# A change to a kernel

A Trainium2 kernel in Tile. Each change is traced through the code before it is run; then its result is given, and at the end why.

## The inputs

From the reference program:

~~~python
D_MODEL = 1024
BATCH = 1
SEQ = 256
DEPTH = 2
GRID_W = 64
CTX_LEN = 256
RET_HEADS = 4
RET_DK = 128
RET_DV = 128
RET_CHUNK = 128
NA_HEADS = 8
NA_DH = 64
NA_WIN_R = 8
NA_WIN_C = 16
NA_QB = NA_WIN_C
NA_KBW = 2 * NA_WIN_C
POOL_SIZES = (2, 4, 8, 16)
POOL_GROUP = D_MODEL // len(POOL_SIZES)
MOE_GROUPS = 4
MOE_PER_GROUP = 8
MOE_EXPERTS = MOE_GROUPS * MOE_PER_GROUP
MOE_HIDDEN = D_MODEL // 2
MOE_TOPK = 2
ROPE_BASE = 10000.0
LN_EPS = 1e-5
N_MOD = 6
DEEPNORM_ALPHA = (2 * DEPTH) ** 0.25
DEEPNORM_BETA = (8 * DEPTH) ** -0.25
RET_QKW = RET_HEADS * RET_DK
RET_VW = RET_HEADS * RET_DV
NA_W = NA_HEADS * NA_DH
MIX_W = RET_VW + NA_W
OFF_RK = 0
OFF_RV = OFF_RK + RET_QKW
OFF_NK = OFF_RV + RET_VW
OFF_NV = OFF_NK + NA_W
KV_COLS = OFF_NV + NA_W
OFF_RQ = KV_COLS
OFF_RG = OFF_RQ + RET_QKW
OFF_NQ = OFF_RG + RET_VW
IN_COLS = OFF_NQ + NA_W
kernel_name = 'hybrid_retention_natten_pool_hmoe_dit'
_drawn_inputs = setup_inputs
def setup_inputs(seed: int = 0) -> dict:
    key = jax.random.key(seed)
    ks = jax.random.split(key, 21)
    f32 = jnp.float32
    def nrm(k, shape, scale):
        return jax.random.normal(k, shape, f32) * scale
    n_ab = (DEPTH + 1) // 2
    n_pool = DEPTH // 2
    base_log_decay = -(5.0 + jnp.arange(RET_HEADS, dtype=f32)) * jnp.log(2.0)
    return {
        'x': nrm(ks[0], (BATCH, SEQ, D_MODEL), 1.0),
        'c': nrm(ks[1], (BATCH, D_MODEL), 1.0),
        'ctx': nrm(ks[2], (BATCH, CTX_LEN, D_MODEL), 1.0),
        'c_ctx': nrm(ks[3], (D_MODEL,), 1.0),
        'w_mod': nrm(ks[4], (DEPTH, D_MODEL, N_MOD * D_MODEL), 0.5 * D_MODEL ** -0.5),
        'b_mod': nrm(ks[5], (DEPTH, N_MOD * D_MODEL), 0.02),
        'ln_g': 1.0 + nrm(ks[6], (DEPTH, 2, D_MODEL), 0.02),
        'ln_b': nrm(ks[7], (DEPTH, 2, D_MODEL), 0.02),
        'ab_w_in': nrm(ks[8], (n_ab, D_MODEL, IN_COLS), D_MODEL ** -0.5),
        'ab_w_out': nrm(ks[9], (n_ab, MIX_W, D_MODEL), DEEPNORM_BETA * MIX_W ** -0.5),
        'ab_log_decay': base_log_decay + nrm(ks[10], (n_ab, 2, RET_HEADS), 0.05),
        'ab_rpb': nrm(ks[11], (n_ab, NA_HEADS, 2 * NA_WIN_R - 1, 2 * NA_WIN_C - 1), 0.1),
        'pool_w': nrm(ks[12], (n_pool, len(POOL_SIZES), POOL_GROUP, POOL_GROUP), DEEPNORM_BETA * POOL_GROUP ** -0.5),
        'pool_scale': 1.0 + nrm(ks[13], (n_pool, D_MODEL), 0.1),
        'moe_w_r1': nrm(ks[14], (DEPTH, D_MODEL, MOE_GROUPS), D_MODEL ** -0.5),
        'moe_b_r1': nrm(ks[15], (DEPTH, MOE_GROUPS), 0.01),
        'moe_w_r2': nrm(ks[16], (DEPTH, MOE_GROUPS, D_MODEL, MOE_PER_GROUP), D_MODEL ** -0.5),
        'moe_b_r2': nrm(ks[17], (DEPTH, MOE_GROUPS, MOE_PER_GROUP), 0.01),
        'moe_w_gate': nrm(ks[18], (DEPTH, MOE_EXPERTS, D_MODEL, MOE_HIDDEN), D_MODEL ** -0.5),
        'moe_w_up': nrm(ks[19], (DEPTH, MOE_EXPERTS, D_MODEL, MOE_HIDDEN), D_MODEL ** -0.5),
        'moe_w_down': nrm(ks[20], (DEPTH, MOE_EXPERTS, MOE_HIDDEN, D_MODEL), DEEPNORM_BETA * MOE_HIDDEN ** -0.5),
    }
def setup_inputs(seed=0):
    import zlib
    import numpy as np
    out = dict(_drawn_inputs(seed))
    spreads = {}
    factors = {'ctx': 2.889,
     'b_mod': 4.933,
     'ab_log_decay': 24.008,
     'ab_rpb': 64.0,
     'pool_scale': 5.708,
     'moe_b_r1': 200.0,
     'moe_b_r2': 47.877}
    for name, (base, spread) in spreads.items():
        noise = np.random.default_rng([zlib.crc32(name.encode()), seed]).standard_normal(out[name].shape)
        drawn = base * np.exp(spread * noise) if base else spread * noise
        out[name] = jnp.asarray(drawn.astype(out[name].dtype))
    for name, factor in factors.items():
        out[name] = (out[name] * factor).astype(out[name].dtype)
    return out
~~~

## The kernel

This version passes the check below. Parts that the changes do not touch are left out, as marked.

~~~python
import math
from contextlib import ExitStack
import numpy as np
import concourse.bass as bass
import concourse.tile as tile
from concourse import mybir
from concourse._compat import with_exitstack
F32 = mybir.dt.float32
I32 = mybir.dt.int32
F32R = mybir.dt.float32r
AF = mybir.ActivationFunctionType
ALU = mybir.AluOpType
AX = mybir.AxisListType
PSUM = bass.MemoryType.PSUM
P = 128
SEQ = 256
D = 1024
NJ = 8
GRID_W = 64
HR = 4
HN = 8
EPS = 1e-5
ALPHA = (2 * 2) ** 0.25
NE = 32
NSTATIC = 3
BIG = 16384.0
ROT = 4
NB = 136
NSLOT = 9
MSB = 2
C_ID, C_COS, C_SIN, C_U, C_IOTA, C_KROW, C_KCOL, C_LT4, C_LT8, C_CAP, C_END = (
    0, 128, 256, 384, 512, 768, 800, 802, 818, 882, 914)
PIECES = [1, 1, 1, 3, 2, 2, 2, 2, 2] + [1] * 23
# ... lines 34 to 48 left out
    key = (31 - e) + np.where(e < NSTATIC, (NSTATIC - e) * BIG, 0)
    k[:, C_KROW:C_KROW + NE] = key[None]
    k[:NE, C_KCOL] = key
    k[:NE, C_KCOL + 1] = e
    k[:, C_LT4:C_LT4 + 16] = (np.arange(4)[None, :] < np.arange(4)[:, None]).reshape(-1)[None]
    k[:, C_LT8:C_LT8 + 64] = (np.arange(8)[None, :] < np.arange(8)[:, None]).reshape(-1)[None]
    k[:, C_CAP:C_CAP + NE] = 32.0 * np.array(PIECES, np.float32)[None]
    band = np.zeros((SEQ, 4, SEQ), np.float32)
    pos = np.arange(SEQ)
    for gi, w in enumerate((2, 4, 8, 16)):
        lo = np.clip(pos - w // 2, 0, SEQ)
        hi = np.clip(pos + (w - w // 2), 0, SEQ)
        kk = np.arange(SEQ)[:, None]
        band[:, gi] = ((kk >= lo[None]) & (kk < hi[None])) / (hi - lo).astype(np.float32)[None]
        band[pos, gi, pos] -= 1.0
    band = band.reshape(2, P, 4, SEQ)
    band = np.stack([band[0, :, :, 0:NB], band[1, :, :, SEQ - NB:]], axis=1)
    band = np.ascontiguousarray(band)
    return k, band
def lay_bias(rpb):
    rpb = np.asarray(rpb)[0]
    out = np.full((2, GRID_W, HN, 6, GRID_W), -1e30, np.float32)
    qc = np.arange(GRID_W)
    ws = np.clip(qc - 8, 0, GRID_W - 16)
    for q in range(GRID_W):
        kc = np.arange(ws[q], ws[q] + 16)
        for r2 in range(2):
            for d in range(6):
                out[r2, q, :, d, kc] = rpb[:, d - 2 - r2 + 7, kc - q + 15].T
    out = out.reshape(P, HN // 2, 12, GRID_W)
    return np.concatenate([out, np.zeros((P, HN // 2, 4, GRID_W), np.float32)], axis=2)
@with_exitstack
def kern(ctx: ExitStack, tc: tile.TileContext, x, c, cx, c_ctx, w_mod, b_mod, ln, w_in, w_out,
         log_decay, bias, pool_w, pool_scale, wr, br, w_gate, w_up, w_down, consts, band, out):
    nc = tc.nc
    V, S, G, T = nc.vector, nc.scalar, nc.gpsimd, nc.tensor
    keep = ctx.enter_context(tc.tile_pool(name="keep", bufs=1))
    mrp = ctx.enter_context(tc.tile_pool(name="mrp", bufs=2))
    bigp = ctx.enter_context(tc.tile_pool(name="big", bufs=NSLOT))
    ring = ctx.enter_context(tc.tile_pool(name="ring", bufs=4))
    dpool = ctx.enter_context(tc.tile_pool(name="dscr", bufs=1, space=bass.MemoryType.DRAM))
    kc = keep.tile([P, C_END], F32, name="kc")
    h = keep.tile([P, 2, D], F32, name="h")
    tp = keep.tile([P, 2, NJ, P], F32, name="tp")
    one1 = keep.tile([P, 1], F32, name="one1")
    ones = one1.to_broadcast([P, P])
    scc = keep.tile([P, 2, NJ], F32, name="scc")
    rows = keep.tile([P, D], F32, name="rows")
    zb = keep.tile([P, 2], mybir.dt.bfloat16, name="zb")
    bm = keep.tile([96, P], F32, name="bm")
    mods = dpool.tile([2, 6 * D], F32, name="mods")
    fus = dpool.tile([4, 2, D], F32, name="fus")
    ident = kc[:, C_ID:C_ID + P]
    umat = kc[:, C_U:C_U + P]
    iota = kc[:, C_IOTA:C_IOTA + 256]
    def big_tile(name, dt=F32):
        return bigp.tile([P, 4096], dt, tag="big", name=name)
    def bc():
        return ring.tile([P, D], F32, tag="bc", name="bc")
    nrow = [0]
    def row_load(src):
        n = src.shape[0]
        r = -(-nrow[0] // n) * n % 4
        nrow[0] = r + n
        G.dma_start(out=rows.rearrange("(g r) n -> g r n", r=32)[r:r + n, 0, :], in_=src)
        return range(r, r + n)
    def row_cast(rs):
        ts = []
        for r in rs:
            t = bc()
            G.partition_broadcast(t, rows[32 * r:32 * r + 1, :], channels=P)
            ts.append(t)
        return ts
    def bvec(src):
        return row_cast(row_load(src))
    def mod_bc(L, m):
        return bvec(mods[L:L + 1, m * D:(m + 1) * D])[0]
    wrt = keep.tile([P, NJ, 36], F32, name="wrt")
    brt = keep.tile([36, 1], F32, name="brt")
    def router_weights(L):
        G.dma_start(out=wrt, in_=wr[L])
        G.dma_start(out=brt, in_=br[L].rearrange("(p n) -> p n", n=1))
    def mod_load(w, L, m, half):
        src = w_mod[L, :, m * D + half * 512:m * D + half * 512 + 512].rearrange("(p j) n -> p j n", j=NJ)
        if len(w) == 1:
            nc.sync.dma_start(out=w[0].rearrange("p (j n) -> p j n", j=NJ), in_=src)
        else:
            for k in range(2):
                nc.sync.dma_start(out=w[k].rearrange("p (j n) -> p j n", j=4), in_=src[:, 4 * k:4 * k + 4])
    def mod_piece(pp, w, L, m, half, col=None, cs=None, summed=False):
        lo = m * D + half * 512
        wj = w if summed else [v[:, 512 * j:512 * j + 512] for v in w for j in range(NJ // len(w))]
        r = 4 * (12 * L + 2 * m + half)
        pm = pp.tile([P, 512], F32, tag="ps", name="pm")
        for g in range(4):
            T.matmul(pm[32 * g:32 * g + 32, 0:P], ident[0:96, r + g:r + g + 1].to_broadcast([96, 32]), bm, start=True, stop=False)
        for j in range(len(wj)):
            cj = ones[:, 0:32] if summed else scc[:, 0, j:j + 1].to_broadcast([P, 32]) if col is None else cs[:, j, :]
            for g in range(4):
                T.matmul(pm[32 * g:32 * g + 32, 0:P], cj, wj[j][:, g * P:g * P + P], start=False, stop=j == len(wj) - 1)
        mr = mrp.tile([P, P], F32, tag="mr", name="mr")
        if m in (1, 4):
            V.tensor_scalar(out=mr, in0=pm[:, 0:P], scalar1=1.0, scalar2=None, op0=ALU.add)
        else:
            V.tensor_copy(mr, pm[:, 0:P])
        if col is not None:
            pt = pp.tile([P, 512], F32, tag="ps", name="pt")
            T.transpose(pt[:, 0:P], mr, ident)
            V.tensor_copy(col[:, :, 4 * half:4 * half + 4], pt[:, 0:P].rearrange("p (g s r) -> p s g r", g=4, s=2)[:, :, :, 0])
        else:
            G.dma_start(out=mods[L, lo:lo + 512].rearrange("(g n) -> g n", g=4), in_=mr.rearrange("(g r) n -> g r n", r=32)[:, 0, :])
    def fuse(f, i, L, which, m):
        f = f[0:8, 0:512].rearrange("p (k n) -> p k n", k=4)
        G.dma_start(out=f[:, 0:2, :], in_=ln[L, which].rearrange("k (a b) -> a k b", a=8))
        G.dma_start(out=f[:, 2:4, :], in_=mods[L if which == 0 else L + 1, m * D:(m + 2) * D].rearrange("(k a b) -> a k b", k=2, a=8))
        G.tensor_mul(f[:, 0, :], f[:, 0, :], f[:, 3, :])
        G.tensor_mul(f[:, 1, :], f[:, 1, :], f[:, 3, :])
        G.tensor_add(f[:, 1, :], f[:, 1, :], f[:, 2, :])
        G.dma_start(out=fus[i].rearrange("k (a b) -> a k b", a=8), in_=f[:, 0:2, :])
    def layer_norm(z, g, b, dst, xn=True, done=None, rest=None):
        def as_z(ap, z):
            return ap.rearrange("p (a n) -> p a n", a=2) if len(z.shape) == 3 else ap
        st = keep.tile([P, 2, 2, 6], F32, tag="lnst", name="lnst")
        mv = keep.tile([P, 2, 2], F32, tag="lnmv", name="lnmv")
        rs = keep.tile([P, 2, 2], F32, tag="lnrs", name="lnrs")
        zz = {}
        def stats(tt):
            zz[tt] = [z(tt, hf) for hf in range(2)]
            for hf in range(2):
                V.bn_stats(out=st[:, tt, hf, :], in_=zz[tt][hf])
        for tt in range(2):
            if tt not in zz:
                stats(tt)
            if rest and not tt:
                stats(1)
            zs = zz[tt]
            V.bn_aggr(out=mv[:, tt, :], in_=st[:, tt, :, :].rearrange("p a b -> p (a b)"))
            r0, r1 = rs[:, tt, 0:1], rs[:, tt, 1:2]
            V.tensor_scalar(out=r0, in0=mv[:, tt, 1:2], scalar1=EPS, scalar2=None, op0=ALU.add)
            V.reciprocal(r0, r0)
            S.activation(r0, r0, AF.Sqrt)
            for hf in range(2):
                sl = slice(hf * 512, hf * 512 + 512)
                o, cut = dst(tt, hf)
                z_ = zs[hf]
# ... lines 194 to 199 left out
            for hf in range(0 if rest else 2):
                sl = slice(hf * 512, hf * 512 + 512)
                o, cut = dst(tt, hf)
                V.scalar_tensor_tensor(out=o, in0=o, scalar=r0, in1=cut(b[:, sl]), op0=ALU.mult, op1=ALU.add)
# ... lines 204 to 210 left out
    def add_h(y, gate=None):
        def z(tt, hf):
            sl = slice(hf * 512, hf * 512 + 512)
            zh, yv = h[:, tt, sl], y[tt, hf]
            if gate is not None:
                V.tensor_mul(yv, yv, gate[:, sl])
            if len(yv.shape) == 3:
                z3 = zh.rearrange("p (a n) -> p a n", a=2)
                V.scalar_tensor_tensor(out=z3, in0=z3, scalar=ALPHA, in1=yv, op0=ALU.mult, op1=ALU.add)
            else:
                V.scalar_tensor_tensor(out=zh, in0=zh, scalar=ALPHA, in1=yv, op0=ALU.mult, op1=ALU.add)
            return zh
        return z
    def finish_h(L, which, rs=None, w=1024):
        g, b = row_cast(row_load(ln[L, which]) if rs is None else rs)
        def step(f, t, tt, sl):
            f(h[:, tt, sl], h[:, tt, sl], t[:, sl])
        return [lambda f=f, t=t, tt=tt, n=n: step(f, t, tt, slice(n, n + w))
                for tt in range(2) for f, t in ((V.tensor_mul, g), (V.tensor_add, b)) for n in range(0, D, w)]
    def perm_dst(tt, hf):
        return tp[:, tt, :, 64 * hf:64 * hf + 64].rearrange("p j a -> p a j"), lambda v: v.rearrange("p (a j) -> p a j", j=NJ)
    def flat(tt, hf):
        return tp[:, tt, 4 * hf:4 * hf + 4, :].rearrange("p j a -> p (j a)"), lambda v: v
    def flat_h(tt, hf):
        return h[:, tt, hf * 512:hf * 512 + 512], lambda v: v
# ... lines 236 to 240 left out
    def slot_at(k):
        if k not in slots:
            slots[k] = big_tile("slot")
        return slots[k]
    def slot():
        nslot[0] += 1
        return slot_at((nslot[0] - 1) % NSLOT)
    def expert_parts(eid, cond=None):
        kw = {} if cond is None else {"cond": cond}
        views = []
        def gu(hf):
            wv = slot().rearrange("p (m j n) -> p m j n", m=2, j=4)
            for m, src in ((0, wgf), (1, wuf)):
                s = src[bass.ds(eid, 1)].rearrange("o (p j) n -> p (o j) n", j=NJ)[:, 4 * hf:4 * hf + 4, :]
                nc.sync.dma_start(out=wv[:, m, :, :], in_=s, **kw)
            views.append(wv)
        def dn():
            wv = slot().rearrange("p (g n) -> p g n", g=4)
            nc.sync.dma_start(out=wv, in_=wdf[bass.ds(eid, 1)].rearrange("o (g p) n -> p (o g) n", p=P), **kw)
            views.append(wv)
        return [lambda: gu(0), lambda: gu(1), dn], views
    pre_parts, pre = [], []
    for e in range(NSTATIC):
        p_, v_ = expert_parts(e)
        pre_parts += p_
        pre.append(v_)
    with ExitStack() as ax:
        at = ax.enter_context(tc.tile_pool(name="att", bufs=1))
        wk = ax.enter_context(tc.tile_pool(name="attw", bufs=2))
        pp = ax.enter_context(tc.tile_pool(name="attps", bufs=8, space=PSUM))
        def ps():
            return pp.tile([P, 512], F32, tag="ps", name="ps")
        hhi, hlo = [big_tile(f"h{i}", F32R).rearrange("p (j n) -> p j n", j=NJ) for i in range(2)]
        whi, wlo = [big_tile(f"w{i}", F32R).rearrange("p (k n) -> p k n", k=2) for i in range(2)]
        sta = [big_tile(f"sta{i}") for i in range(2)]
        unit = [t[:, 2048 * k:2048 * k + 2048] for t in sta for k in range(2)]
        bk, bv_, bq = [big_tile(f"b{i}") for i in range(3)]
        rkT = bk[:, 0:2048].rearrange("p (h n) -> p h n", h=HR)
        nkT = bk[:, 2048:4096].rearrange("p (h n) -> p h n", h=4)
        nv = bv_[:, 0:2048].rearrange("p (t n) -> p t n", t=4)
        rv = bv_[:, 2048:4096].rearrange("p (t n) -> p t n", t=4)
        hx = bv_[:, 2048:4096].rearrange("p (t n) -> p t n", t=2)
        rqT = bq[:, 0:1024].rearrange("p (h n) -> p h n", h=HR)
        nqT = bq[:, 1024:2048].rearrange("p (h n) -> p h n", h=4)
        pTt = [bq[:, 2048 + 1024 * i:3072 + 1024 * i].rearrange("p (k n) -> p k n", k=4) for i in range(2)]
        cs = bq[:, 2048:2304].rearrange("p (j r) -> p j r", j=NJ)
        hraw = [t.rearrange("p (j n) -> p j n", j=NJ) for t in (bv_[:, 0:2048], bk[:, 2048:4096])]
        yT = tp.rearrange("p t j a -> p (t j a)").rearrange("p (j n) -> p j n", j=NJ)
        dd = tp.rearrange("p t j a -> p (t j a)").rearrange("p (k t n) -> p k t n", k=4, t=2)
        cc = at.tile([P, 2, NJ], F32, name="cc")
        nc.sync.dma_start(out=cc[:, 0, :], in_=c[0].rearrange("(p j) -> p j", j=NJ))
        nc.sync.dma_start(out=cc[:, 1, :], in_=c_ctx.rearrange("(p j) -> p j", j=NJ))
        ld = at.tile([P, 8], F32, name="ld")
        S.dma_start(out=ld, in_=log_decay[0].rearrange("a b -> (a b)").unsqueeze(0).partition_broadcast(P))
        S.dma_start(out=bm, in_=b_mod.rearrange("l (a b) -> (l a) b", b=P))
        V.memset(one1, 1.0)
        V.memset(zb, 0.0)
        side = []
        def pump(n):
            for _ in range(n):
                if side:
                    side.pop(0)()
        def split(raw, k):
            for i in range(2):
                sl = slice(1024 * i, 1024 * i + 1024)
                S.copy(whi[:, k, sl], raw[:, sl])
                V.tensor_sub(wlo[:, k, sl], raw[:, sl], whi[:, k, sl].bitcast(F32))
        def three(out_, a, b, start, stop):
            n = len(a)
            ps_ = [(0, 0), (1, 0), (0, 1)]
            for i, (k, l) in enumerate(ps_):
                for j in range(n):
                    T.matmul(out_, a[j][k], b[j][l], start=start and i == 0 and j == 0, stop=stop and i == 2 and j == n - 1)
        def tok(tt):
            def mm(p, k, w):
                three(p, [[v[:, 4 * k + j, tt * P:tt * P + P] for v in (hhi, hlo)] for j in range(4)],
                      [[v[:, j, :] for v in w] for j in range(4)], k == 0, k == 1)
            return mm
        def feat(f, n):
            def mm(p, k, w):
                three(p[:, 0:n], [[v[:, j, f * P:f * P + P] for v in w] for j in range(4)],
                      [[v[:, 4 * k + j, 0:n] for v in (hhi, hlo)] for j in range(4)], k == 0, k == 1)
            return mm
        def turn(src, dst, lo, scale):
            def fin():
                pt = ps()
                for hh in range(HR):
                    T.transpose(pt[:, hh * P:hh * P + P], src[:, hh, :], ident)
                S.mul(dst[:, :, lo:lo + P], pt.rearrange("p (h n) -> p h n", h=HR), scale)
            side.append(fin)
        def rope(p, tt, dst, scale):
            p = p.rearrange("p (h d) -> p h d", h=HR)
            co = kc[:, C_COS + 64 * tt:C_COS + 64 * tt + 64].unsqueeze(1).to_broadcast([P, HR, 64])
            si = kc[:, C_SIN + 64 * tt:C_SIN + 64 * tt + 64].unsqueeze(1).to_broadcast([P, HR, 64])
            rt = bc()
            o = rt[:, 0:512].rearrange("p (h d) -> p h d", h=HR)
            a = rt[:, 512:768].rearrange("p (h d) -> p h d", h=HR)
            b = rt[:, 768:1024].rearrange("p (h d) -> p h d", h=HR)
            V.tensor_mul(o[:, :, 0:64], p[:, :, 0:64], co)
            V.tensor_mul(a, p[:, :, 64:128], si)
            V.tensor_mul(o[:, :, 64:128], p[:, :, 64:128], co)
            V.tensor_mul(b, p[:, :, 0:64], si)
            G.tensor_sub(o[:, :, 0:64], o[:, :, 0:64], a)
            G.tensor_add(o[:, :, 64:128], o[:, :, 64:128], b)
            turn(o, dst, tt * P, scale)
        def rk_out(i, p):
            if i < 2:
                rope(p, i, rkT, 1.0)
            else:
                rt = bc()[:, 0:512]
                S.copy(rt, p)
                turn(rt.rearrange("p (h d) -> p h d", h=HR), rkT, i * P, 1.0)
# ... lines 353 to 363 left out
        def na_scores(f, qt):
            if qt == 0:
                bxs[f] = wk.tile([P, 16, GRID_W], F32, tag="bx", name="bx")
                G.dma_start(out=bxs[f], in_=bias[:, f])
            pr = [ps(), ps()]
            for e in range(2):
                T.matmul(pr[e], nqT[64 * e:64 * e + 64, f, qt * P:qt * P + P], nkT[64 * e:64 * e + 64, f, :], start=True, stop=True)
            for e in range(2):
                s = wk.tile([P, 512], F32, tag="nas", name="nas", bufs=4)
                mx = wk.tile([P, 4], F32, tag="namx", name="namx", bufs=4)
                bf = bxs[f].rearrange("p a b -> p (a b)")
                o = (6 * e + 2 - 2 * qt) * GRID_W
                step = 12 * GRID_W - o
                bv = bf[:, o:o + 256].unsqueeze(1).to_broadcast([P, 2, 256])
                ap_ = [list(a_) for a_ in bv.ap]
                ap_[1][0] = step
# ... lines 380 to 386 left out
        def na_trans(f, qt):
            for e in range(2):
                s = soft.pop((f, qt, e))
                pt = ps()
                for k in range(4):
                    T.transpose(pt[:, k * P:k * P + P], s[:, k * P:k * P + P], ident)
                S.copy(pTt[e][:, :, qt * P:qt * P + P], pt.rearrange("p (k n) -> p k n", k=4))
        def na_out(f):
            po = ps()
            for k in range(4):
                for e in range(2):
                    hd = 2 * f + e
                    T.matmul(po[64 * e:64 * e + 64, 0:256], nv[:, k, hd * 64:hd * 64 + 64], pTt[e][:, k, :], start=k == 0, stop=k == 3)
            V.tensor_copy(yT[:, 4 + f, :], po[:, 0:256])
        def na_tasks():
            q = []
            for f in range(4):
                for qt in range(2):
                    q.append((lambda f=f, qt=qt: na_scores(f, qt), lambda f=f, qt=qt: na_trans(f, qt)))
            side.append(q[0][0])
            for i in range(8):
                if i + 1 < 8:
                    side.append(q[i + 1][0])
                side.append(q[i][1])
                if i % 2:
                    side.append(lambda f=i // 2: na_out(f))
        rpo = []
        dec, sds, yy = [], [], []
        def ret_scores(hh):
            for a in range(2):
                p = ps()
                for b in range(2):
                    jt = 2 * a + b
                    T.matmul(p[:, b * 256:b * 256 + 256], rkT[:, hh, jt * P:jt * P + P], rqT[:, hh, :], start=True, stop=True)
                V.tensor_mul(sds[0][:, hh, 2 * a:2 * a + 2, :], p.rearrange("p (b n) -> p b n", b=2), dec[hh][:, 2 * a:2 * a + 2, :])
        def ret_out(hh):
            if not rpo:
                rpo.extend([ps(), ps()])
            for tt in range(2):
                for jt in range(4):
                    T.matmul(rpo[tt][:, hh * P:hh * P + P], sds[0][:, hh, jt, tt * P:tt * P + P], rv[:, jt, hh * P:hh * P + P],
                             start=jt == 0, stop=jt == 3)
        st = at.tile([P, 2, HR, 6], F32, name="st")
        mv = at.tile([P, 2, HR, 2], F32, name="mv")
        rs = at.tile([P, 2, HR], F32, name="rs")
        def ret_norm(tt):
            for hh in range(HR):
                V.bn_stats(out=st[:, tt, hh, :], in_=rpo[tt][:, hh * P:hh * P + P])
                V.bn_aggr(out=mv[:, tt, hh, :], in_=st[:, tt, hh, :])
            V.tensor_scalar(out=rs[:, tt, :], in0=mv[:, tt, :, 1], scalar1=EPS, scalar2=None, op0=ALU.add)
            V.reciprocal(rs[:, tt, :], rs[:, tt, :])
            S.activation(rs[:, tt, :], rs[:, tt, :], AF.Sqrt)
            for hh in range(HR):
                sl = slice(hh * P, hh * P + P)
                V.scalar_tensor_tensor(out=rg[:, tt, sl], in0=rpo[tt][:, sl], scalar=mv[:, tt, hh, 0:1], in1=rg[:, tt, sl],
                                       op0=ALU.subtract, op1=ALU.mult)
                V.tensor_scalar(out=rg[:, tt, sl], in0=rg[:, tt, sl], scalar1=rs[:, tt, hh:hh + 1], scalar2=None, op0=ALU.mult)
        def ret_trans():
            pts = []
            for tt in range(2):
                pts.append(ps())
                for hh in range(HR):
                    T.transpose(pts[tt][:, hh * P:hh * P + P], rg[:, tt, hh * P:hh * P + P], ident)
            for tt in range(2):
                pt = pts[tt].rearrange("p (h n) -> p h n", h=HR)
                S.copy(yy[0][:, 0, 0:4, tt * P:tt * P + P], pt)
                V.tensor_sub(yy[0][:, 1, 0:4, tt * P:tt * P + P], pt, yy[0][:, 0, 0:4, tt * P:tt * P + P].bitcast(F32))
        shs = at.tile([P, 2, 2, NJ], F32, name="shs")
        WO = (2, 3, 0, 1)
# ... lines 456 to 464 left out
        def fetch():
            while nl[0] < len(items):
                it = items[nl[0]]
                n = 2 if it[0] == "m" else 1
                if n > free[0]:
                    break
                us = [unit[(nu[0] + i) % 4] for i in range(n)]
                if it[0] == "m":
                    mod_load(us, *it[1:])
                elif it[0] == "w":
                    _, b, k = it
                    nc.sync.dma_start(out=us[0].rearrange("p (j n) -> p j n", j=4),
                                      in_=w_in[0, k * 512:k * 512 + 512, b * 512:(b + 1) * 512].rearrange("(j p) n -> p j n", j=4))
                else:
                    r = WO[it[1]] * 256
                    nc.sync.dma_start(out=us[0].rearrange("p (j n) -> p j n", j=2),
                                      in_=w_out[0, r:r + 256, :].rearrange("(j p) n -> p j n", p=P))
                nu[0] += n
                free[0] -= n
                nl[0] += 1
                ready.append((it, us))
                if nl[0] == 8:
                    nc.sync.dma_start(out=kc[:, C_U:], in_=consts[:, C_U:])
                if nl[0] == 3:
                    nc.sync.dma_start(out=hx, in_=cx[0].rearrange("(t p) d -> p t d", p=P))
        def take(kind, use):
            it, us = ready.pop(0)
            assert it[0] == kind
            use(us, *it[1:])
            free[0] += len(us)
            fetch()
        late = []
        def mod_sum(us, L, m, hf):
            t1 = wk.tile([P, 512], F32, tag="ms1", name="ms", bufs=MSB)
            for j in range(8):
                w, cj = us[j // 4][:, 512 * (j % 4):512 * (j % 4) + 512], scc[:, 0, j:j + 1]
                if j == 0:
                    V.tensor_scalar(out=t1, in0=w, scalar1=cj, scalar2=None, op0=ALU.mult)
                else:
                    V.scalar_tensor_tensor(out=t1, in0=w, scalar=cj, in1=t1, op0=ALU.mult, op1=ALU.add)
            rs_ = [t1]
            late.append(lambda: mod_piece(pp, rs_, L, m, hf, summed=True))
        def do_mods():
            while late:
                late.pop(0)()
            while ready and ready[0][0][0] == "m":
                take("m", mod_sum)
        def mod_col():
            take("m", lambda us, L, m, hf: mod_piece(pp, us, L, m, hf, col=shs[:, m], cs=cs))
        def take_w(k):
            take("w", lambda us, *_: split(us[0], k))
        nc.sync.dma_start(out=kc[:, 0:C_U], in_=consts[:, 0:C_U])
        nc.sync.dma_start(out=h, in_=x[0].rearrange("(t p) d -> p t d", p=P))
        fetch()
        router_weights(0)
        S.activation(scc, cc, AF.Silu)
        for s in range(2):
            V.tensor_copy(cs[:, :, 16 * s:16 * s + 16], scc[:, s, :].unsqueeze(2).to_broadcast([P, NJ, 16]))
        ee = at.tile([P, 8], F32, name="ee")
        S.activation(ee, ld, AF.Exp)
        ea = at.tile([P, 8], F32, name="ea")
        V.tensor_scalar(out=ea, in0=ee, scalar1=0.5, scalar2=None, op0=ALU.min)
        z = at.tile([P, 8], F32, name="z")
        V.tensor_scalar(out=z, in0=ea, scalar1=-1.0, scalar2=2.0, op0=ALU.mult, op1=ALU.add)
        V.reciprocal(z, z)
        V.tensor_mul(z, z, ea)
        z2 = at.tile([P, 8], F32, name="z2")
        V.tensor_mul(z2, z, z)
        lg = at.tile([P, 8], F32, name="lg")
        NT = 10
        V.memset(lg, 1.0 / (2 * NT + 1))
        for k in range(NT - 1, -1, -1):
            V.tensor_mul(lg, lg, z2)
            V.tensor_scalar(out=lg, in0=lg, scalar1=1.0 / (2 * k + 1), scalar2=None, op0=ALU.add)
        V.tensor_mul(lg, lg, z)
        V.tensor_scalar(out=lg, in0=lg, scalar1=-2.0, scalar2=None, op0=ALU.mult)
        eb = at.tile([P, 8], F32, name="eb")
        V.tensor_scalar(out=eb, in0=ee, scalar1=0.5, scalar2=None, op0=ALU.max)
        V.tensor_scalar(out=eb, in0=eb, scalar1=-1.0, scalar2=1.0, op0=ALU.mult, op1=ALU.add)
        S.activation(eb, eb, AF.Ln)
        big = at.tile([P, 8], I32, name="big")
        V.tensor_scalar(out=big, in0=ee, scalar1=0.5, scalar2=None, op0=ALU.is_ge)
        V.copy_predicated(lg, big, eb)
        lg256 = at.tile([P, 8], F32, name="lg256")
        V.tensor_scalar(out=lg256, in0=lg, scalar1=256.0, scalar2=None, op0=ALU.mult)
        nlg = at.tile([P, 8], F32, name="nlg")
        V.tensor_scalar(out=nlg, in0=lg, scalar1=-1.0, scalar2=None, op0=ALU.mult)
        di = dd[:, 0].bitcast(I32)
        df, dp, dn = dd[:, 1], dd[:, 2], dd[:, 3]
        G.iota(di, pattern=[[-P, 2], [1, SEQ]], base=0, channel_multiplier=-1)
        V.tensor_copy(df, di)
        V.tensor_scalar(out=dp, in0=df, scalar1=0.0, scalar2=None, op0=ALU.max)
        V.tensor_scalar(out=dn, in0=df, scalar1=0.0, scalar2=-1.0, op0=ALU.min, op1=ALU.mult)
        def decay(hh):
            f, b = slice(hh, hh + 1), slice(4 + hh, 5 + hh)
            dh = ring.tile([P, 4, SEQ], F32, tag="bc", name="dec")
            dec.append(dh)
            ta, tb = [wk.tile([P, 512], F32, tag="nas", name="tdec", bufs=4).rearrange("p (t n) -> p t n", t=2) for _ in range(2)]
            S.activation(dh[:, 0:2, :], dp, AF.Exp, scale=lg[:, f])
            S.activation(ta, dn, AF.Exp, scale=lg[:, b])
            V.tensor_mul(dh[:, 0:2, :], dh[:, 0:2, :], ta)
            for tt in range(2):
                V.tensor_add(dh[:, tt, tt * P:tt * P + P], dh[:, tt, tt * P:tt * P + P], ident)
            S.activation(dh[:, 2:4, :], df, AF.Exp, scale=lg[:, f], bias=lg256[:, f])
            S.activation(tb, df, AF.Exp, scale=nlg[:, b], bias=lg256[:, b])
            V.tensor_add(dh[:, 2:4, :], dh[:, 2:4, :], tb)
        def to_feat(src, dst):
            for j0 in range(0, NJ, 2):
                pt = ps()
                for j in (j0, j0 + 1):
                    for tt in range(2):
                        T.transpose(pt[:, (j - j0) * 256 + tt * P:(j - j0) * 256 + tt * P + P],
                                    src[:, tt, j * P:j * P + P], ident)
                V.tensor_copy(dst[:, j0:j0 + 2, :], pt.rearrange("p (j n) -> p j n", j=2))
        def modulate(s, hf):
            sl = slice(256 * s, 256 * s + 256)
            raw = hraw[s]
            for j in range(4 * hf, 4 * hf + 4):
                if s:
                    S.activation(raw[:, j, :], raw[:, j, :], AF.Identity, scale=shs[:, 1, s, j:j + 1], bias=shs[:, 0, s, j:j + 1])
                else:
                    V.tensor_scalar(out=raw[:, j, :], in0=raw[:, j, :], scalar1=shs[:, 1, s, j:j + 1], scalar2=shs[:, 0, s, j:j + 1],
                                    op0=ALU.mult, op1=ALU.add)
                S.copy(hhi[:, j, sl], raw[:, j, :])
                V.tensor_sub(hlo[:, j, sl], raw[:, j, :], hhi[:, j, sl].bitcast(F32))
        def parts_of(k):
            return [v[:, k, :].rearrange("p (j n) -> p j n", j=4) for v in (whi, wlo)]
# ... lines 592 to 598 left out
        def step(t, some=None):
            n, k = steps[t]
            _, outs, way, *pumps = blocks[n]
            for i in some or range(len(outs)):
                if k == 0:
                    acc[n][i] = ps()
                outs[i](acc[n][i], k, parts_of(t % 2))
                if k:
                    way(i, acc[n][i])
                pump(pumps[k][i])
# ... lines 609 to 653 left out
        fuse(wk.tile([P, 512], F32, tag="nas", name="fz", bufs=4), 0, 0, 0, 3)
# ... lines 655 to 678 left out
    mo = ctx.enter_context(tc.tile_pool(name="mo", bufs=1))
    pa = ctx.enter_context(tc.tile_pool(name="accps", bufs=1, space=PSUM))
    pp = ctx.enter_context(tc.tile_pool(name="mops", bufs=ROT, space=PSUM))
    def ps():
        return pp.tile([P, 512], F32, tag="ps", name="ps")
    gate4 = mo.tile([P, 256], F32, name="gate4")
    def quarters(gate):
        for g in range(4):
            r = slice(32 * g, 32 * g + 32)
            G.tensor_copy(gate4[r, :], gate[r, g * 256:g * 256 + 256])
        return gate4
    zero = zb[:, 0:1].to_broadcast([P, P])
    alphai = mo.tile([P, P], F32, name="alphai")
    G.tensor_scalar(out=alphai, in0=ident, scalar1=ALPHA, scalar2=None, op0=ALU.mult)
    def several(n, shape, name):
        return turns([mo.tile(shape, F32, name=f"{name}{i}") for i in range(n)])
    def turns(ts):
        n = len(ts)
        at_ = [0]
        def nxt():
            at_[0] += 1
            return ts[at_[0] % n]
        return nxt
    se_t = several(1, [P, 2, 4, 32], "se")
    wse_t = several(1, [P, 2, 4, 32], "wse")
    xT4 = mo.tile([P, NJ, 4, 32], F32, name="xT4")
# ... lines 705 to 707 left out
    ct_t = turns([mo.tile([P, 2, P], F32R, name=f"ct{i}") for i in range(2)])
    xT_r = several(1, [P, NJ, 1, 32], "xTr")
    ct_r = turns([mo.tile([P, 2, P], F32R, name="ctr")])
# ... lines 711 to 713 left out
    tick = mo.tile([1, 1], F32, name="tick")
    staged = mo.tile([P, 1024], F32, name="staged")
    stages = [t[:, 512 * i:512 * i + 512] for t in (staged, xT4.rearrange("p j a n -> p (j a n)")) for i in range(2)]
    s_t = turns(stages[0:3])
    y_hi = mo.tile([P, 256], F32R, name="yhi")
    y_lo = mo.tile([P, 256], F32R, name="ylo")
    def acc_tile():
        return pa.tile([P, 2048], F32, tag="acc", name="acc").rearrange("p (g t n) -> p g t n", g=4, t=2)
    def acc_half(acc):
        return lambda tt, hf: acc[:, 2 * hf:2 * hf + 2, tt, :]
    def route(L, mid):
        lgt = mo.tile([P, 2, 36], F32, tag="lgt", name="lgt")
        for tt in range(2):
            tT = []
            for j0 in (0, 4):
                pt = ps()
                for j in range(4):
                    T.transpose(pt[:, j * P:j * P + P], tp[:, tt, j0 + j, :], ident)
                tT.append(s_t())
                S.copy(tT[-1], pt)
# ... lines 734 to 738 left out
            pl = ps()
            T.transpose(pl[:, 0:36], lT, ident[0:36, 0:36])
            V.tensor_copy(lgt[:, tt, :], pl[:, 0:36])
        if mid:
# ... lines 743 to 745 left out
        def t_(shape):
            n = math.prod(shape)
            v = rt[:, used[0]:used[0] + n]
            used[0] += n
            if len(shape) == 1:
                return v
            ax = " ".join("abcd"[:len(shape)])
            return v.rearrange(f"p ({ax}) -> p {ax}", **dict(zip("abcd", shape)))
        def rank(v, n, lo):
            cm, eq, rk = t_([2, n, n]), t_([2, n, n]), t_([2, n])
            li = v.unsqueeze(3).to_broadcast([P, 2, n, n])
            lj = v.unsqueeze(2).to_broadcast([P, 2, n, n])
            V.tensor_tensor(out=eq, in0=lj, in1=li, op=ALU.is_equal)
            V.tensor_mul(eq, eq, kc[:, lo:lo + n * n].rearrange("p (a b) -> p a b", a=n).unsqueeze(1).to_broadcast([P, 2, n, n]))
            V.tensor_tensor(out=cm, in0=lj, in1=li, op=ALU.is_gt)
            V.tensor_add(cm, cm, eq)
            V.tensor_reduce(out=rk, in_=cm, axis=AX.X, op=ALU.add)
            return rk
        lg4 = lgt[:, :, 0:4]
        gh = t_([2, 4])
        V.tensor_scalar(out=gh, in0=rank(lg4, 4, C_LT4), scalar1=0.0, scalar2=None, op0=ALU.is_equal)
        sel, l8 = t_([2, 8]), t_([2, 8, 4])
        V.tensor_tensor(out=l8, in0=lgt[:, :, 4:36].rearrange("p t (g e) -> p t e g", g=4),
                        in1=gh.unsqueeze(2).to_broadcast([P, 2, 8, 4]), op=ALU.mult)
        V.tensor_reduce(out=sel, in_=l8, axis=AX.X, op=ALU.add)
        rk8 = rank(sel, 8, C_LT8)
        o1, o2 = t_([2, 8]), t_([2, 8])
        V.tensor_scalar(out=o2, in0=rk8, scalar1=1.0, scalar2=None, op0=ALU.is_equal)
        V.tensor_scalar(out=o1, in0=rk8, scalar1=0.0, scalar2=None, op0=ALU.is_equal)
        o12 = t_([2, 8])
        V.tensor_add(o12, o1, o2)
        AW = t_([2, 2, 4, 8])
        V.tensor_tensor(out=AW[:, 0], in0=gh.unsqueeze(3).to_broadcast([P, 2, 4, 8]),
                        in1=o12.unsqueeze(2).to_broadcast([P, 2, 4, 8]), op=ALU.mult)
        def a_(k, tt):
            return AW[:, k, tt].rearrange("p a b -> p (a b)")
        pr = ps()
        T.matmul(pr[:, 0:4], umat, a_(0, 0)[:, 0:4], start=True, stop=True)
        T.matmul(pr[:, 4:8], ones, a_(0, 0)[:, 0:4], start=True, stop=False)
        T.matmul(pr[:, 4:8], umat, a_(0, 1)[:, 0:4], start=False, stop=True)
        vs = mo.tile([P, 2, 2, 4], F32, tag="vs", name="vs")
        V.scalar_tensor_tensor(out=vs[:, 0], in0=pr[:, 0:8].rearrange("p (t e) -> p t e", t=2), scalar=1.0, in1=AW[:, 0, :, 0, 0:4],
                               op0=ALU.add, op1=ALU.mult)
        V.tensor_scalar(out=vs[:, 0], in0=vs[:, 0], scalar1=-1.0, scalar2=None, op0=ALU.add)
        def weights():
            mx, ex4, gt_ = t_([2]), t_([2, 4]), t_([2])
            V.tensor_reduce(out=mx, in_=lg4, axis=AX.X, op=ALU.max)
            V.tensor_tensor(out=ex4, in0=lg4, in1=mx.unsqueeze(2).to_broadcast([P, 2, 4]), op=ALU.subtract)
            S.activation(ex4, ex4, AF.Exp)
            v1, v2, tv, e2 = t_([2]), t_([2]), t_([2, 8]), t_([2])
# ... lines 796 to 806 left out
            V.tensor_mul(w2, w1, e2)
            V.tensor_tensor(out=ws, in0=o1, in1=w1.unsqueeze(2).to_broadcast([P, 2, 8]), op=ALU.mult)
            V.tensor_tensor(out=wb, in0=o2, in1=w2.unsqueeze(2).to_broadcast([P, 2, 8]), op=ALU.mult)
            V.tensor_add(ws, ws, wb)
            V.tensor_tensor(out=AW[:, 1], in0=gh.unsqueeze(3).to_broadcast([P, 2, 4, 8]),
                            in1=ws.unsqueeze(2).to_broadcast([P, 2, 4, 8]), op=ALU.mult)
            V.tensor_copy(vs[:, 1], AW[:, 1, :, 0, 0:4])
        def sort():
# ... lines 815 to 819 left out
            prk = ps()
            T.matmul(prk[0:32, 0:128], a_(0, 0), umat, start=True, stop=True)
            T.matmul(prk[0:32, 128:256], a_(0, 0), ones, start=True, stop=False)
            T.matmul(prk[0:32, 128:256], a_(0, 1), umat, start=False, stop=True)
            keyr = mo.tile([32, 32], F32, tag="keyr", name="keyr")
            V.scalar_tensor_tensor(out=keyr, in0=pc[0:32, 0:32], scalar=32.0, in1=kc[0:32, C_KROW:C_KROW + 32], op0=ALU.mult, op1=ALU.add)
            ccol = mo.tile([32, 64], F32, tag="ccol", name="ccol")
            V.tensor_copy(ccol[:, 0:32], pc[0:32, 32:33].to_broadcast([32, 32]))
            V.tensor_scalar(out=ccol[:, 32:64], in0=kc[0:32, C_KCOL + 1:C_KCOL + 2].to_broadcast([32, 32]), scalar1=float(L * NE), scalar2=None, op0=ALU.add)
            keyc = mo.tile([32, 1], F32, tag="keyc", name="keyc")
            V.scalar_tensor_tensor(out=keyc, in0=ccol[:, 0:1], scalar=32.0, in1=kc[0:32, C_KCOL:C_KCOL + 1], op0=ALU.mult, op1=ALU.add)
            gtm = mo.tile([32, 32], F32, tag="gtm", name="gtm")
            V.tensor_scalar(out=gtm, in0=keyr, scalar1=keyc, scalar2=None, op0=ALU.is_gt)
            posc = mo.tile([32, 1], F32, tag="posc", name="posc")
            V.reduce_sum(out=posc, in_=gtm, axis=AX.X)
            pm = mo.tile([32, 32], F32, tag="pm", name="pm")
            V.tensor_scalar(out=pm, in0=iota[0:32, 0:32], scalar1=posc, scalar2=None, op0=ALU.is_equal)
            yield
            pi = ps()
            T.matmul(pi[0:32, 0:32], ccol[:, 0:32], pm, start=True, stop=True)
            T.matmul(pi[0:32, 32:64], ccol[:, 32:64], pm, start=True, stop=True)
            ci = mo.tile([32, 65], I32, tag="ci", name="ci")
            V.tensor_copy(ci[:, 0:64], pi[0:32, 0:64])
            cap = mo.tile([32, 32], F32, tag="gtm", name="gtm")
# ... lines 844 to 848 left out
            for k in range(2):
                for tt in range(2):
                    T.transpose(pat[0:32, (2 * k + tt) * P:(2 * k + tt) * P + P], a_(k, tt), ident)
            awt = stages[0][0:32].rearrange("p (k t n) -> p k t n", k=2, t=2)
            V.tensor_copy(awt, pat[0:32, :].rearrange("p (k t n) -> p k t n", k=2, t=2))
# ... lines 854 to 857 left out
            for tt in range(2):
                T.matmul(pv[:, tt * 32:tt * 32 + 32], vt[:, tt, :], pm, start=True, stop=True)
                T.matmul(pv[:, 64 + tt * 32:64 + tt * 32 + 32], awt[:, 1, tt, :], pm, start=True, stop=True)
            vw = mo.tile([P, 2, 2, 32], F32, tag="vw", name="vw")
            V.tensor_copy(vw, pv[:, 0:128].rearrange("p (k t n) -> p k t n", k=2, t=2))
# ... lines 863 to 879 left out
    def gather1(vw, p, xT):
# ... lines 881 to 891 left out
        for a in range(2):
            T.transpose(pt[:, a * P:a * P + P], xg[:, a * P:a * P + P], ident)
        V.tensor_copy(xT.rearrange("p (q a) n -> p a q n", a=2), pt[:, 0:256].rearrange("p (a q n) -> p a q n", a=2, q=4))
        return end
    def places(vw, p, k, ct_t=ct_t, wt_t=wt_t):
        io = iota[:, 32 * k:32 * k + 32]
        wse = wse_t()
        for tt in range(2):
            V.tensor_scalar(out=wse[:, tt], in0=io.unsqueeze(1).to_broadcast([P, 4, 32]), scalar1=vw[:, 0, tt, p:p + 1],
                            scalar2=vw[:, 1, tt, p:p + 1], op0=ALU.is_equal, op1=ALU.mult)
        pc = ps()
        for tt in range(2):
            T.transpose(pc[:, tt * P:tt * P + P], wse[:, tt].rearrange("p q t -> p (q t)"), ident)
        ct, wt = ct_t(), wt_t()
        V.tensor_scalar(out=ct, in0=pc[:, 0:256].rearrange("p (t n) -> p t n", t=2), scalar1=0.0, scalar2=None, op0=ALU.is_gt)
        V.tensor_reduce(out=wt, in_=pc[:, 0:256], axis=AX.X, op=ALU.add)
        return ct, wt
    def gate_up(ws):
        return lambda j: ws[j // 4][:, :, j % 4, :]
# ... lines 911 to 925 left out
    def flip_h(hg, hT_t=hT_t):
        ph = ps()
        T.transpose(ph[:, 0:P], hg, ident)
        hTt = hT_t()
        anchor[0] = V.tensor_copy(hTt, ph[:, 0:P])
        return hTt
    def down(wq, hTt, wt, gate):
        py = ps()
        for q in range(4):
            w = wq(q)
            for g in range(4):
                T.matmul(py[32 * g:32 * g + 32, 0:256], hTt[:, 32 * q:32 * q + 32], w[:, g * 256:g * 256 + 256], start=q == 0, stop=q == 3)
        y = staged[:, 0:256]
        V.scalar_tensor_tensor(out=y, in0=py[:, 0:256], scalar=wt, in1=gate, op0=ALU.mult, op1=ALU.mult)
        S.copy(y_hi, y)
        V.tensor_sub(y_lo, y, y_hi.bitcast(F32))
    def scatter(ct, acc, last=False):
        for tt in range(2):
            for i, y in enumerate((y_hi, y_lo)):
                for g in range(4):
                    r = slice(32 * g, 32 * g + 32)
                    T.matmul(acc[:, g, tt, :], ct[r, tt, :], y[r, :], start=False, stop=last and tt == 1 and i == 1)
    def over(L, vw, ci, p, k, acc, gate):
        e = G.value_load(ci[0:1, 32 + p:33 + p], min_val=L * NE, max_val=L * NE + NE - 1)
        xT, = gather([(vw, p, k)], xT_r)
        ct, wt = places(vw, p, k, ct_r, wt_r)
        def up(j):
            w = staged.rearrange("p (m n) -> p m n", m=2)
            for m, src in ((0, wgf), (1, wuf)):
                G.dma_start(out=w[:, m:m + 1, :], in_=src[bass.ds(e, 1)].rearrange("o (p j) n -> p (o j) n", j=NJ)[:, j:j + 1, :])
            return w
        def dn(q):
            w = staged
            G.dma_start(out=w.unsqueeze(1), in_=wdf[bass.ds(e, 1)].rearrange("o (g p) n -> p (o g) n", p=P)[:, q:q + 1, :])
            return w
        down(dn, flip_h(hidden(up, xT)), wt, gate)
        scatter(ct, acc)
    ORDER = [0, 1, 2, 12, 13, 3, 14, 26, 15, 4, 16, 27, 17, 5, 18, 28, 19, 6, 20, 29, 21, 22, 23, 7, 30, 24, 8, 31, 25, 11, 10, 9]
    OVER_AT = 20
    def max_chunks(p):
        if p < NSTATIC:
            return 8
        return -(-min(256, 512 // (p - NSTATIC + 1)) // 32)
    def moe(L, pre, gate, hooks, mid=None):
        vs, weights, sort = route(L, mid)
        acc = acc_tile()
        for g in range(4):
            T.matmul(acc[:, g].rearrange("p t n -> p (t n)"), zero, zb[:, 0:1].to_broadcast([P, 512]), start=True, stop=False)
        loaded = {p: pre[p] for p in range(NSTATIC)}
        seq = ORDER
# ... lines 976 to 978 left out
        def count(p):
            return nc.values_load(ci[0:1, p:p + 1], min_val=0, max_val=256)
        def more():
            if nxt[0] == len(seq):
                return None
            p = seq[nxt[0]]
            nxt[0] += 1
            e = nc.sync.value_load(ci[0:1, 32 + p:33 + p], min_val=L * NE, max_val=L * NE + NE - 1)
            n_ = nc.sync.value_load(ci[0:1, p:p + 1], min_val=0, max_val=256)
            parts, loaded[p] = expert_parts(e, cond=n_ > 0)
            for q in parts[:2]:
                q()
            return parts[2]
        def rest(p, n, k):
            with tc.If(n > 32 * k):
                over(L, vw, ci, p, k, acc, gate)
                if k + 1 < max_chunks(p):
                    rest(p, n, k + 1)
# ... lines 997 to 999 left out
        def vals(p):
            return vs if p < NSTATIC else vw
        xs = {}
        def batch(r):
            for r_, x_ in zip(begins[r], gather([(vals(runs[q][1]), *runs[q][1:3]) for q in begins[r]])):
                xs[r_] = x_
# ... lines 1006 to 1013 left out
        for r, (i, p, k, final) in enumerate(runs):
# ... lines 1015 to 1035 left out
            if r + 1 == len(runs):
                scatter(pending, acc, last=True)
            if todo:
                with tc.issue_after(anchor[0].ins):
# ... lines 1040 to 1048 left out
            if i == 10:
                for tt in range(2):
                    for g in range(4):
                        T.matmul(acc[:, g, tt, :], alphai, h[:, tt, g * 256:g * 256 + 256], start=False, stop=False)
            if i == OVER_AT:
                scatter(pending, acc)
                pending = None
                with tc.If(nc.values_load(ci[0:1, 64:65], min_val=0, max_val=256) > 0, preferred_fallthrough_block=False):
                    for p_ in ORDER:
                        if max_chunks(p_) > PIECES[p_]:
# ... lines 1059 to 1074 left out
    def hook0b():
        lnr.append(row_load(fus[2]))
        lnr.append(row_load(ln[0, 1]))
    def mid0():
        for m, hf, k in m1[2:]:
            mod_piece(pp, [slot_at(k)], 1, m, hf)
        for q in pre_parts[5:]:
            q()
# ... lines 1083 to 1100 left out
    for pz in pzs:
        T.matmul(pz, zero, zb[:, 0:1].to_broadcast([P, 512]), start=True, stop=False)
    def windows(src, tt, last):
        for cb in range(8):
            n0 = (cb % 2) * 256 + tt * (SEQ - NB)
            T.matmul(pzs[cb // 2][:, n0:n0 + NB], src[:, cb * P:cb * P + P], bd[:, tt, cb // 2, :], start=False, stop=last and cb % 2 == 1)
    for tt in range(2):
        windows(bf, tt, False)
    end = layer_norm(acc_half(acc), gf, bf, flat, rest=lambda tt, r0: S.mul(bd[:, tt], bd[:, tt], r0))
    for tt in range(2):
        windows(hm[:, tt], tt, tt == 1)
    with tc.issue_after(end.ins):
        V.tensor_mul(pw, pw, gate2.rearrange("p (g n) -> p g n", g=4).unsqueeze(2).to_broadcast([P, 4, 2, 256]))
        for f in finish_h(0, 1, lnr[1]):
            f()
# ... lines 1116 to 1130 left out
    def hook1():
        steps = finish_h(1, 0, w=512)
        lnb.extend(bvec(ln[1, 1]))
        return steps
    gate = quarters(mod_bc(1, 5))
    acc = moe(1, pre, gate, {3: hook1})
    gf, bf = lnb
    layer_norm(acc_half(acc), gf, bf, flat_h, xn=False,
               done=lambda tt: nc.sync.dma_start(out=out[0, tt * P:tt * P + P, :], in_=h[:, tt, :]))
RET_SCALE = 128 ** -0.5
def arrays_of(inputs):
# ... lines 1142 to 1149 left out
    return [('x', a['x']), ('c', a['c']), ('ctx', a['ctx']), ('c_ctx', a['c_ctx']), ('w_mod', a['w_mod']),
            ('b_mod', a['b_mod']), ('ln', np.stack([a['ln_g'], a['ln_b']], axis=2)), ('ab_w_in', a['ab_w_in']),
            ('ab_w_out', a['ab_w_out']), ('ab_log_decay', a['ab_log_decay']), ('ab_rpb', lay_bias(a['ab_rpb'])),
            ('pool_w', a['pool_w']), ('pool_scale', a['pool_scale']),
# ... lines 1154 to 1156 left out
_OUTS = [((1, SEQ, D), 'float32')]
def kernel(**inputs):
    import concourse.bacc as _bacc
    from concourse.bass_utils import run_bass_kernel_spmd as _run
    nc = _bacc.Bacc("TRN2", target_bir_lowering=False, num_devices=1)
    arrays, args = {}, []
    for name, a in arrays_of(inputs):
        arrays[f"in_{name}_dram"] = a
        args.append(nc.dram_tensor(f"in_{name}_dram", a.shape, mybir.dt.from_np(a.dtype), kind="ExternalInput").ap())
    for i, (shape, dtype) in enumerate(_OUTS):
        args.append(nc.dram_tensor(f"out_{i}_dram", shape, mybir.dt.from_np(np.dtype(dtype)), kind="ExternalOutput").ap())
# ... lines 1168 to 1172 left out
~~~

## The check

Each version is built for the chip and then run in the instruction-level simulator with its race detector on. The run must end, and the outputs must be finite and agree with the reference within bounds. A version can fail by a data race, a semaphore race, a deadlock, NaN or inf, wrong values, a read of memory that it has not written, or a refusal by the build. The simulator fills memory that was never written with NaN and refuses most reads of bytes that still belong to an earlier tile. Tile gives a tile its slot at its first write; tiles of one tag take their slots in the order in which the code first writes them, while other ready work may be reordered; a deadlock over slots is found when the kernel is built.

## Change 1, to the kernel above

~~~diff
--- before.py
+++ after.py
@@ -95,7 +95,8 @@
     scc = keep.tile([P, 2, NJ], F32, name="scc")
     rows = keep.tile([P, D], F32, name="rows")
     zb = keep.tile([P, 2], mybir.dt.bfloat16, name="zb")
-    bm = keep.tile([96, P], F32, name="bm")
+    bm = keep.tile([96, 3, P], mybir.dt.bfloat16, name="bm")
+    one3 = keep.tile([96, 32], mybir.dt.bfloat16, name="one3")
     mods = dpool.tile([2, 6 * D], F32, name="mods")
     fus = dpool.tile([4, 2, D], F32, name="fus")
     ident = kc[:, C_ID:C_ID + P]
@@ -141,7 +142,7 @@
         r = 4 * (12 * L + 2 * m + half)
         pm = pp.tile([P, 512], F32, tag="ps", name="pm")
         for g in range(4):
-            T.matmul(pm[32 * g:32 * g + 32, 0:P], ident[0:96, r + g:r + g + 1].to_broadcast([96, 32]), bm, start=True, stop=False)
+            T.matmul(pm[32 * g:32 * g + 32, 0:P], one3[:, (r + g) % 32:(r + g) % 32 + 1].to_broadcast([96, 32]), bm[:, (r + g) // 32, :], start=True, stop=False)
         for j in range(len(wj)):
             cj = ones[:, 0:32] if summed else scc[:, 0, j:j + 1].to_broadcast([P, 32]) if col is None else cs[:, j, :]
             for g in range(4):
@@ -292,7 +293,9 @@
         nc.sync.dma_start(out=cc[:, 1, :], in_=c_ctx.rearrange("(p j) -> p j", j=NJ))
         ld = at.tile([P, 8], F32, name="ld")
         S.dma_start(out=ld, in_=log_decay[0].rearrange("a b -> (a b)").unsqueeze(0).partition_broadcast(P))
-        S.dma_start(out=bm, in_=b_mod.rearrange("l (a b) -> (l a) b", b=P))
+        bmf = bq[0:96, 2304:2688].rearrange("p (k n) -> p k n", k=3)
+        for i in range(3):
+            S.dma_start(out=bmf[32 * i:32 * i + 32], in_=b_mod.rearrange("l (a b) -> (l a) b", b=P).rearrange("(k i) n -> i k n", i=32))
         V.memset(one1, 1.0)
         V.memset(zb, 0.0)
         side = []
@@ -516,6 +519,15 @@
         nc.sync.dma_start(out=kc[:, 0:C_U], in_=consts[:, 0:C_U])
         nc.sync.dma_start(out=h, in_=x[0].rearrange("(t p) d -> p t d", p=P))
         fetch()
+        V.tensor_copy(bm, bmf)
+        for i in (1, 2, 2):
+            q = slice(32 * i, 32 * i + 32)
+            V.tensor_sub(bmf[q], bmf[q], bm[q])
+            V.tensor_copy(bm[q], bmf[q])
+        for i in range(1, 3):
+            q = slice(32 * i, 32 * i + 32)
+            V.tensor_copy(one3[q], ident[q, q])
+        V.tensor_copy(one3[0:32], ident[0:32, 0:32])
         router_weights(0)
         S.activation(scc, cc, AF.Silu)
         for s in range(2):
~~~

### Trace

**Step 1. The hunks.**
- Hunk 1: `bm` goes from `[96, P]` F32 (512 B per partition) to `[96, 3, P]` bf16 (768 B). New `one3` is `[96, 32]` bf16 (64 B). Both are in `keep`.
- Hunk 2: the bias matmul in `mod_piece` takes stationary `one3[:, (r+g)%32]`, broadcast to 32 columns, and moving `bm[:, (r+g)//32, :]`. The target `pm`, tag "ps", is unchanged.
- Hunk 3: the single load of `bm` becomes three ScalarE-queue DMAs into `bmf`, a view of `bq[0:96, 2304:2688]`.
- Hunk 4: after `fetch()`, VectorE builds `bm` from `bmf` and `one3` from `ident`.

**Step 2. Which bias rows land where?**
`b_mod` viewed as `(l a) b` has 2*6144/128 = 96 rows. `"(k i) n -> i k n", i=32` puts row 32k+i at `[i, k]`, giving shape [32, 3, 128]. The destination `bmf[32*i:32*i+32]` is [32, 3, 128], from 2688-2304 = 384 = 3*128 columns. For i = 0, 1, 2 the partitions are 0-31, 32-63 and 64-95, so three full copies of the 96 rows are stacked. Each partition takes three runs of 512 B, far below the descriptor limit. Dtype is F32 on both sides, so no cast is asked of a ScalarE-queue DMA. All 96 x 384 elements are written before `V.tensor_copy(bm, bmf)`.

**Step 3. Does the loop `(1, 2, 2)` form a split?**
After `V.tensor_copy(bm, bmf)`, every block holds hi = bf16(f).
- Trip 1, i=1, partitions 32-63: `bmf` = f-hi, then `bm` = mid.
- Trip 2, i=2, partitions 64-95: `bmf` = f-hi, `bm` = mid.
- Trip 3, i=2 again: `bmf` = f-hi-mid, `bm` = lo.

Block 0 keeps hi, block 1 mid, block 2 lo. The repeated 2 is needed rather than a slip. The differences are formed in fp32 and hi+mid+lo carries about 24 bits, so the bias returns at fp32 quality.

**Step 4. Is `one3` the right selector?**
`ident[q, q]` with q = 32:64 takes partitions 32-63 and columns 32-63, a diagonal block, hence a 32x32 identity; 64:96 and 0:32 do likewise. So `one3[32i+c, c]` = 1 and the other entries of each block are 0. Column c has ones at partitions c, 32+c and 64+c. The contraction over 96 partitions with `bm[:, k, :]` yields hi+mid+lo of row 32k+c. All 96 x 32 entries are written, by the two loop trips and the last copy. The contents of `ident` come from `make_consts`, partly left out; the transposes using `ident` as identity need the same contents.

**Step 5. Indices in `mod_piece`.**
`r = 4*(12*L + 2*m + half)`.
- First: L=0, m=0, half=0 gives r=0; columns 0-3, k=0.
- Middle: L=0, m=4, half=1 gives r=36; r+g = 36..39, columns 4-7, k=1; row 32+4 = 36 is correct.
- Last: L=1, m=5, half=1 gives r=92; 92..95, columns 28-31, k=2; row 64+28 = 92.

The old code picked row r+g as well. Nothing runs past 32 columns or k=2.

**Step 6. Is the matmul legal, and may it share a group with fp32 matmuls?**
Both operands are bf16 and start at partition 0 with K=96. The stationary operand has a zero step over 32 columns, as does `zero = zb[:, 0:1].to_broadcast([P, P])`, also bf16. A column starting at an odd multiple of 2 bytes is fine: the Trainium skill's SBUF page only asks for a multiple of the element size. The output is fp32, 32 partitions from 32g, 128 columns, in one bank. The group opens with `start=True` per quadrant g, and later matmuls use `start=False`. By the skill's PSUM page, the clear covers that bank on the written quadrants only, so the four g groups do not wipe one another. The accumulator holds fp32 sums whatever the input dtype. No new accumulation in bf16 appears: the bf16 outputs are plain copies.

**Step 7. Do the bytes of `bmf` collide with other views of `bq`?**
Printed views are `rqT` 0:1024, `nqT` 1024:2048, `cs` 2048:2304, and `pTt` 2048:3072 and 3072:4096. `cs` ends exactly where `bmf` starts. `pTt[0]` covers `bmf`, but its printed writer is `S.copy(pTt[e]...)` in `na_trans`, traced after the setup. The views belong to one tile, so Tile orders that ScalarE write behind VectorE's last read of `bmf`. In the other direction, nothing printed reads `bmf` after the third trip. `dd` and `yT` live in `tp`, not `bq`.

**Step 8. Does the earlier first write of `bq` upset the slots of "big"?**
`bq` now gets its slot at the `S.dma_start`, ahead of the first write of `sta` in `fetch()`; formerly the first printed write was the `cs` copy. At its start attention makes nine tiles of this tag: `hhi, hlo, whi, wlo, sta0, sta1, bk, bv_, bq`, and `NSLOT = 9`. All fit without waiting. The expert slots come later and need releases. `bq`'s printed last users are `pTt` and the query views, which precede the output projection that still uses `unit` in `sta`. Even if the tenth tile had to wait for the first slot, that slot would be no later than it was with `sta0` there. No cycle is seen; the exact calls in lines 655-678 are left out.

**Step 9. Order of producers and readers.**
`bm` and `one3` are written right after `fetch()`. `fetch` itself only issues loads; in the printed lines `mod_piece` is reached through `mod_col`, `do_mods` or `mid0`, whose uses come later. `kc[:, 0:C_U]` is loaded before `fetch()`, so `ident` exists when it is copied. RAW between neighbouring VectorE ops, such as `tensor_sub(bmf[q])` then `tensor_copy(bm[q], bmf[q])`, does need a semaphore by the skill's VectorE page, and Tile emits it since both instructions access tracked tiles. `tensor_sub`'s two SBUF inputs both start at 32 or both at 64, the same quadrant, so the hang condition does not arise.

**Step 10. Space.**
Growth is 256 + 64 = 320 B per partition. Printed tiles in the attention phase: big 147456, ring 16384, mrp 1024, keep about 26000, att about 800, attw about 20600 (bx 8192, nas 8192, ms1 4096, namx about 128). The sum is near 212300 before the change, against about 212992 usable; adding 320 gives about 212600. Where `rg` and the tiles of lines 353-363 and 380-386 live is not printed, so the total cannot be closed. The printed tiles still fit with the increase, and the staging buffer costs nothing because it lies in `bq`.

**Step 11. Weighing.**
Values, indices, dtypes and ordering all come out right. The riskiest new access is `bmf` inside `bq`; it is closed by `cs = bq[:, 2048:2304]` ending at its first byte and by `pTt` being written only later. The residual doubt is a build refusal over 320 B in a tight SBUF, which no printed line establishes. The forecast is that the version should pass.

Verdict before the run: it passes the check (chance of passing: 83 in 100).

### Result

The version passed the check. It also gave the right result on a Trainium2 chip.

## Why change 1 passed

A near version read memory that it had not written, or went out of bounds:

~~~text
RuntimeError: Attempt to read data for sbuf tensor kc_69 (id: 6) accessed memory that's uninitialized
~~~

From that version to this one:

~~~diff
--- before.py
+++ after.py
@@ -299,13 +299,4 @@
         V.memset(one1, 1.0)
         V.memset(zb, 0.0)
-        V.tensor_copy(bm, bmf)
-        for i in (1, 2, 2):
-            q = slice(32 * i, 32 * i + 32)
-            V.tensor_sub(bmf[q], bmf[q], bm[q])
-            V.tensor_copy(bm[q], bmf[q])
-        for i in range(1, 3):
-            q = slice(32 * i, 32 * i + 32)
-            V.tensor_copy(one3[q], ident[q, q])
-        V.tensor_copy(one3[0:32], ident[0:32, 0:32])
         side = []
         def pump(n):
@@ -529,4 +520,13 @@
         nc.sync.dma_start(out=h, in_=x[0].rearrange("(t p) d -> p t d", p=P))
         fetch()
+        V.tensor_copy(bm, bmf)
+        for i in (1, 2, 2):
+            q = slice(32 * i, 32 * i + 32)
+            V.tensor_sub(bmf[q], bmf[q], bm[q])
+            V.tensor_copy(bm[q], bmf[q])
+        for i in range(1, 3):
+            q = slice(32 * i, 32 * i + 32)
+            V.tensor_copy(one3[q], ident[q, q])
+        V.tensor_copy(one3[0:32], ident[0:32, 0:32])
         router_weights(0)
         S.activation(scc, cc, AF.Silu)
~~~

The place easiest to break is where the new VectorE block sits in the program. `one3` is copied from `ident`, which is only a view, `kc[:, C_ID:C_ID + P]`, and `kc` is filled by `nc.sync.dma_start(out=kc[:, 0:C_U], in_=consts[:, 0:C_U])`. Tile makes a read wait only for writes traced before it, so the copies must come after that load in the code. They do here: the load stands before `fetch()`, the copies after it.

The near version had the same lines just after `V.memset(zb, 0.0)`, ahead of the load. Its message names `kc_69` as uninitialized. In the moved block only the three `one3` copies read `kc`, so the read is likely `V.tensor_copy(one3[q], ident[q, q])` on its first trip. The `bm` lines moved too, but their source `bmf` is filled by the three ScalarE-queue DMAs above both positions.

The rule that unwritten memory must as a rule not be read comes from the check and the message. The order comes from the code. No chip run of the near version is shown; there `one3` would take whatever `kc`'s bytes held.

The values hold because block 0 keeps the high part, block 1 the middle and block 2, subtracted twice, the low; each column of `one3` sums the three.

The trace in hindsight. The forecast was right. Step 9 decided it: "`kc[:, 0:C_U]` is loaded before `fetch()`, so `ident` exists when it is copied", which is the very order the near version breaks; steps 3 to 5 close the values. The closing step ranked `bmf` inside `bq` as the riskiest access, ahead of that order. Recounted: 384 columns from 2304 to 2688, r of 0, 36 and 92, 320 B of growth, 800 B for the printed `at` tiles and 20608 B for the printed `attw` tiles all hold. Step 8's release order and step 10's total rested on left-out lines; the result settles that the space suffices and that no slot deadlock arises.

To carry over. When setup code that reads a view of a constant tile is added or moved, find the load that fills the underlying tile, here `kc` behind `ident`, and check that it is traced earlier; Tile cannot wait for a write that comes later in the code.
